# Two-layer trunk: attention, state-space and recurrent branches, then routed experts

A Trainium2 kernel in Tile, and a series of changes to it. Each change is traced through the code, then its result is given.

The kernel runs 256 tokens of width 1024 through two layers, each with a modulated norm, projections feeding an attention, a state-space and a recurrent branch, a merge and an output product, and then routed experts. `Ring` streams weight tiles in by DMA on the sync queue, `Job.prepare` splits each tile of the "feat", "tok", "branch" and "out" jobs into a high and a low F32R page, and `mm3` accumulates three products in PSUM. `Pages` counts 42 slots of tag "page"; many smaller tiles share tag "half", and PSUM has four "pm" and four "pside" banks. Branch work runs as Python generators in `Side`, advanced between the products of `go_on`. Tile derives the semaphores from the recorded reads and writes, and `first_part` of layer 0 also fixes the engines' order with `manual_schedule`.

## The inputs

The reference program's inputs, by name, type and shape:

~~~text
x: float32 [1, 256, 1024]
c: float32 [1, 1024]
positions: int32 [1, 256]
ada_w: float32 [2, 1024, 6144]
ada_b: float32 [2, 6144]
norm1_g: float32 [2, 1024]
norm2_g: float32 [2, 1024]
w_in: float32 [2, 1024, 16416]
ssd_conv_w: float32 [2, 4, 4096]
ssd_conv_b: float32 [2, 4096]
ssd_dt_bias: float32 [2, 32]
ssd_a_log: float32 [2, 32]
ssd_d: float32 [2, 32]
ssd_norm_g: float32 [2, 2048]
lru_conv_w: float32 [2, 4, 1280]
lru_conv_b: float32 [2, 1280]
lru_w_r: float32 [2, 16, 80, 80]
lru_b_r: float32 [2, 1280]
lru_w_i: float32 [2, 16, 80, 80]
lru_b_i: float32 [2, 1280]
lru_lambda: float32 [2, 1280]
w_br_attn: float32 [2, 512, 1024]
w_br_ssd: float32 [2, 2048, 1024]
w_br_lru: float32 [2, 1280, 1024]
w_out: float32 [2, 1024, 1024]
router_wg: float32 [2, 1024, 4]
router_bg: float32 [2, 4]
router_we: float32 [2, 1024, 4, 8]
router_be: float32 [2, 4, 8]
exp_w_gate: float32 [2, 32, 1024, 512]
exp_w_up: float32 [2, 32, 1024, 512]
exp_w_down: float32 [2, 32, 512, 1024]
final_g: float32 [1024]
~~~

## The kernel

This version passes the check below. Parts that the changes do not touch are left out, as marked.

~~~python
import math
from collections import deque
from contextlib import ExitStack, nullcontext
import numpy as np
import concourse.bass as bass
import concourse.tile as tile
from concourse import mybir
F32 = mybir.dt.float32
F32R = mybir.dt.float32r
I32 = mybir.dt.int32
AF = mybir.ActivationFunctionType
OP = mybir.AluOpType
AX = mybir.AxisListType
DEPTH = 2
EPS = 1e-6
NEG = -1e30
CAP = 64
N_PAGES, N_HALF = 42, 11
DENSE, BRANCH, OUT, MOE = (4, 8), (99, 9), (99, 4), (99, 0)
IF_AT, MOE_IF, MOE_CLAIM, MOE_LAST = 8, 6, 7, 3
LEAD, OUT_LEAD = 4, 3
Q0, K0, V0, Z0, X0, DT0, LG0, LX0, MG0 = 0, 1536, 3072, 4608, 6656, 10752, 10784, 12064, 13344
def _chunks():
    ch = []
    def put(kind, i, c0, n=512):
        ch.append((kind, i, [(c0, c0 + n)]))
    b0, c0 = X0 + 2048, X0 + 3072
    for s in range(2):
        put("B", s, b0 + 512 * s)
        put("C", s, c0 + 512 * s)
        put("X", 2 * s, X0 + 1024 * s)
        put("X", 2 * s + 1, X0 + 1024 * s + 512)
        for i in (2 * s, 2 * s + 1):
            put("z", i, Z0 + 512 * i)
    for g in range(3):
        put("v", g, V0 + 512 * g)
    for hp in range(4):
        for kind, base in (("q", Q0), ("k", K0)):
            ch.append((kind, hp, [(base + (8 * g + 2 * hp + j) * 64 + 32 * e, base + (8 * g + 2 * hp + j) * 64 + 32 * e + 32)
                                  for e in range(2) for g in range(3) for j in range(2)]))
    for n in range(2):
        put("m", (n, 1), MG0 + 1024 + 512 * n)
    put("lx", 0, LX0)
    put("lx", 1, LX0 + 512)
    ch.append(("lxg", 0, [(LX0 + 1024, LX0 + 1280), (LG0, LG0 + 256)]))
    put("lg", 0, LG0 + 256)
    put("lg", 1, LG0 + 768)
    for b in (0, 2):
        for n in range(2):
            put("m", (n, b), MG0 + 1024 * b + 512 * n)
    return ch
CHUNKS = _chunks()
CHUNK_W = [sum(hi - lo for lo, hi in pieces) for _, _, pieces in CHUNKS]
CHUNK_AT = [1024 * sum(CHUNK_W[:i]) for i in range(len(CHUNKS) + 1)]
def _straddles(i):
    return 0 < i < 10 and (128 * i) % 80 != 0
LRU_B = [0]
for _i in range(10):
    LRU_B.append(LRU_B[-1] + (4 if _straddles(_i) else 2))
_COLS = {}
_nc = 0
# ... lines 62 to 65 left out
NCOL = _nc
MODC = _COLS["cw"][0]
_CONST = {}
def _consts():
    i = np.arange(128)
    parts = []
    def put(name, a):
        off = sum(p.shape[1] for p in parts)
        _CONST[name] = (off, off + a.shape[1])
        parts.append(np.ascontiguousarray(a, dtype=np.float32))
# ... lines 76 to 93 left out
CONSTS = _consts()
EARLY = _CONST["mask"][0]
def bc(ap, shape):
    return ap.to_broadcast(shape)
class Pages:
    def __init__(self, pool, n):
        self.pool, self.n, self.live, self.on_free = pool, n, 0, None
    def get(self, shape, dtype, name):
        assert self.live < self.n, name
        self.live += 1
        return self.pool.tile(shape, dtype, name=name, tag="page")
    def free(self, n=1):
        self.live -= n
        if self.on_free:
            self.on_free()
class Ring:
    def __init__(self, nc, pages, loads):
        self.nc, self.pages, self.loads = nc, pages, deque(loads)
        self.ready = deque()
        self.reserve = 0
        self.ahead = 8
        pages.on_free = self.pump
        self.on = False
    def start(self):
        self.on = True
        self.pump()
    def pump(self):
        while self.on and self.loads and len(self.ready) < self.ahead and self.pages.live < self.pages.n - self.reserve:
            self.issue()
    def issue(self):
        shape, src = self.loads.popleft()
        t = self.pages.get(shape, F32, "w")
        self.last = self.nc.sync.dma_start(t, src).ins
        self.ready.append(t)
    def take(self):
        if not self.ready:
            self.issue()
        t = self.ready.popleft()
        self.pump()
        return t
class Side:
    def __init__(self):
        self.clock, self.threads = 0, []
    def add(self, gen):
        self.threads.append([self.clock, gen])
# ... lines 139 to 150 left out
    def drain(self, keep=0):
        while len(self.threads) > keep:
            self.tick(99)
def trunk(tc, a, out):
    nc = tc.nc
    ctx = ExitStack()
    with ctx:
        cpool = ctx.enter_context(tc.tile_pool(name="const", bufs=1))
        small = ctx.enter_context(tc.tile_pool(name="small", bufs=1))
        ppool = ctx.enter_context(tc.tile_pool(name="pages", bufs=N_PAGES))
        psum = ctx.enter_context(tc.tile_pool(name="ps", bufs=1, space=bass.MemoryType.PSUM))
        Trunk(tc, nc, a, out, cpool, small, ppool, psum).run()
class Trunk:
    def __init__(self, tc, nc, a, out, cpool, small, ppool, psum):
        self.tc, self.nc, self.a, self.out = tc, nc, a, out
        self.cpool, self.small, self.psum = cpool, small, psum
        self.pages = Pages(ppool, N_PAGES)
        self.side = Side()
        self.table_op = None
    def const(self, name):
        lo, hi = _CONST[name]
        return self.cn[:, lo:hi]
    def col(self, l, name):
        lo, hi = _COLS[name]
        if lo < MODC:
            return self.modc[:, l, lo:hi]
        assert l == self.cols_of
        return self.cols[:, lo - MODC:hi - MODC]
    def k(self, shape, name, bufs=2, dtype=F32):
        return self.small.tile(shape, dtype, name=name, tag=name, bufs=bufs)
    def half(self, shape, name, dtype=F32):
        return self.small.tile(shape, dtype, name=name, tag="half", bufs=N_HALF)
    def warm(self, f, after):
        t = self.k([128, 1], "warm", 1)
        self.act(t, after, f, scale=0.0)
    def pm(self):
        t = self.psum.tile([128, 512], F32, name="pm", tag="pm", bufs=4)
        return t
    def ps(self):
        t = self.psum.tile([128, 512], F32, name="pside", tag="pside", bufs=4)
        return t
    def after(self, ins):
        return self.tc.issue_after(ins) if ins else nullcontext()
    def mm(self, o, l, r, start=True, stop=True):
        return self.nc.tensor.matmul(o, l, r, start=start, stop=stop, skip_group_check=True)
    def mm3(self, o, lh, ll, rh, rl, start, stop):
        self.mm(o, lh, rh, start, False)
        self.mm(o, lh, rl, False, False)
        self.mm(o, ll, rh, False, stop)
    def tr(self, o, i):
        self.nc.tensor.transpose(o, i, self.ident)
    def act(self, o, i, f, chain=False, **kw):
        if not chain and f in (AF.Copy, AF.Identity, AF.Square):
            self.nc.scalar.activation(out=o, in_=i, func=f, **kw)
            return
        with self.after(self.table_op):
            self.table_op = self.nc.scalar.activation(out=o, in_=i, func=f, **kw).ins
    def copy(self, o, i):
        self.nc.scalar.activation(out=o, in_=i, func=AF.Copy)
    def tt(self, o, x, y, op):
        self.nc.vector.tensor_tensor(out=o, in0=x, in1=y, op=op)
    def ts(self, o, x, s1, op0, s2=None, op1=None):
        if op1 is None:
            self.nc.vector.tensor_scalar(o, x, s1, None, op0=op0)
        else:
            self.nc.vector.tensor_scalar(o, x, s1, s2, op0=op0, op1=op1)
    def stt(self, o, x, s, y, op0, op1):
        self.nc.vector.scalar_tensor_tensor(out=o, in0=x, scalar=s, in1=y, op0=op0, op1=op1)
    def rmax(self, o, x):
        self.nc.vector.tensor_reduce(out=o, in_=x, axis=AX.X, op=OP.max)
    def rsum(self, o, x):
        self.nc.vector.tensor_reduce(out=o, in_=x, axis=AX.X, op=OP.add)
    def split_act(self, hi, lo, src):
        self.copy(hi, src)
        self.tt(lo, src, hi.bitcast(F32), OP.subtract)
    def run(self):
        nc, a = self.nc, self.a
        self.cn = self.cpool.tile([128, CONSTS.shape[1]], F32, name="cn")
        self.modc = self.cpool.tile([128, DEPTH, MODC], F32, name="modc")
        self.x = [self.pages.get([128, 1024], F32, f"x{b}") for b in range(2)]
        cT = self.cpool.tile([128, 8], F32, name="cT")
        pos = self.cpool.tile([128, 2], I32, name="pos")
        nc.scalar.dma_start(cT, a["c"])
        for b in range(2):
            nc.scalar.dma_start(self.x[b], a["x"][b * 128:(b + 1) * 128])
        nc.scalar.dma_start(self.modc, a["modc"])
        nc.scalar.dma_start(self.cn[:, 0:EARLY], a["consts"][:, 0:EARLY])
        nc.gpsimd.dma_start(pos, a["positions"])
        self.load_cols(0)
        self.ident = self.const("ident")
        self.eps = self.cpool.tile([128, 1], F32, name="eps")
        nc.vector.memset(self.eps, EPS)
        self.ler = self.cpool.tile([128, 128], F32R, name="ler")
        self.oner = self.cpool.tile([128, 1], F32R, name="oner")
        self.gtr = self.cpool.tile([128, 128], F32R, name="gtr")
        self.acol = [self.cpool.tile([128, 32], F32, name=f"acol{l}") for l in range(DEPTH)]
        ca = self.k([128, 8], "ca", 1)
        self.act(ca, cT, AF.Silu)
        self.c32 = self.cpool.tile([128, 8, 32], F32, name="c32")
        self.ca = ca
        jobs = self.jobs = [self.layer_jobs(l) for l in range(DEPTH)]
        loads = []
        for l in range(DEPTH):
            for phase in jobs[l]:
                loads += [j.loads[q] for j, q in phase if q is not None]
# ... lines 256 to 266 left out
    def load_cols(self, l):
        self.cols = self.k([128, NCOL - MODC], "cols", 1)
        self.rows = self.k([128, 100], "rows", 1)
        self.nc.gpsimd.dma_start(self.cols, self.a["cols"][l])
        self.nc.gpsimd.dma_start(self.rows, self.a["rows"][l])
        self.cols_of = l
    def rope_tables(self, pos):
        nc = self.nc
        pf = self.k([128, 2], "pf", 1)
        nc.vector.tensor_copy(pf, pos)
        self.cos = self.cpool.tile([128, 2, 32], F32, name="cos")
        self.sin = self.cpool.tile([128, 2, 32], F32, name="sin")
        self.nsin = self.cpool.tile([128, 2, 32], F32, name="nsin")
        t = self.half([128, 2, 2, 32], "ang")
        ang, kk = t[:, 0], t[:, 1]
        for b in range(2):
            self.ts(ang[:, b], self.const("freq"), pf[:, b:b + 1], OP.mult)
        big = 12582912.0
        self.ts(kk, ang, 1.0 / (2 * math.pi), OP.mult, big, OP.add)
        self.ts(kk, kk, big, OP.subtract)
        c1 = 6.28125
        c2 = 0.0019350051879882812
        c3 = 2 * math.pi - c1 - c2
        for c in (c1, c2, c3):
            self.stt(ang, kk, -c, ang, OP.mult, OP.add)
        self.ts(ang, ang, math.pi - 1e-6, OP.min, -(math.pi - 1e-6), OP.max)
        self.act(self.sin, ang, AF.Sin)
        self.stt(kk, ang, -1.0, ang, OP.mult, OP.max)
        self.ts(kk, kk, -1.0, OP.mult, math.pi / 2, OP.add)
        self.act(self.cos, kk, AF.Sin)
        self.ts(self.nsin, self.sin, -1.0, OP.mult)
    def ada_job(self, l, n, kind, i):
        return Job(self, "ada", [([128, 2, 512], self.a["ada_w"][l, n, q]) for q in range(4)], (l, n, kind, i))
    def gate_page(self, l, i):
        g = self.gate[l, i] = self.pages.get([128, 1024], F32, "gate")
        src = self.a["ada_b"][l:l + 1, (2 + 3 * i) * 1024:(3 + 3 * i) * 1024]
        self.nc.gpsimd.dma_start(g, bass.AP(tensor=src.tensor, offset=src.offset, ap=[[0, 128], [1, 1024]]))
    def spread(self, p, row, start=True):
        self.mm(p, self.const("le")[0:1], row, start, True)
    def ada_finish(self, job):
# ... lines 307 to 325 left out
        if i < 8 or 16 <= i < 24:
            g = self.col(l, "n1" if i < 8 else "n2")[:, i % 8:i % 8 + 4]
            self.stt(o, o, 1.0, g, OP.add, OP.mult)
    def rstd(self, o, ss, n):
        self.act(o, ss, AF.Sqrt, scale=1.0 / n, bias=self.eps)
        self.nc.vector.reciprocal(o, o)
    def square(self, b, n, ss, junk):
        self.act(junk, self.x[b][:, 512 * n:512 * n + 512], AF.Square, accum_out=ss[:, n:n + 1])
        if n == 0:
            self.ts(ss[:, 0:1], ss[:, 0:1], 1.0 / 1024, OP.mult, EPS, OP.add)
    def rms(self, ss):
        r = self.k([128, 1], "rs", 4)
        self.act(r, ss[:, 1:2], AF.Sqrt, scale=1.0 / 1024, bias=ss[:, 0:1])
        self.nc.vector.reciprocal(r, r)
        return r
    def norm(self, b, junk):
        ss = self.k([128, 2], "ss", 4)
        for n in range(2):
            self.square(b, n, ss, junk[:, 512 * n:512 * n + 512])
        return self.rms(ss)
    def dense_claim(self):
        self.hT, self.hh, self.hl = [[self.pages.get([128, 4, 256], d, n) for h in range(2)]
                                     for n, d in (("hT", F32), ("hh", F32R), ("hl", F32R))]
    def dense_norm(self, l):
        self.dg = []
        for b in range(2):
            d = self.half([128, 128], "dg")
            self.ts(d, self.ident, self.norm(b, self.hh[b].rearrange("p k t -> p (k t)")), OP.mult)
            self.dg.append(d)
    def dense_x(self, h):
        for kp in (2 * h, 2 * h + 1):
            p = self.ps().rearrange("p (k t) -> p k t", k=2)
            for k in range(2):
                kc = 2 * kp + k
                for b in range(2):
                    self.mm(p[:, k, b * 128:(b + 1) * 128], self.x[b][:, kc * 128:(kc + 1) * 128], self.dg[b])
            self.dense_xT[kp] = p
    def dense_T(self, l, h):
        for i in range(2):
            s = slice(2 * i, 2 * i + 2)
            self.modulate(l, 0, 2 * h + i, self.dense_xT[2 * h + i])
            self.split_act(self.hh[h][:, s], self.hl[h][:, s], self.hT[h][:, s])
            self.prepare_to(2 * h + i + 1 if l else i + 1)
        self.pages.free()
    def modulate(self, l, which, kp, p):
        gs = self.acol[l][:, 16 * which:16 * which + 8]
        sh = self.acol[l][:, 16 * which + 8:16 * which + 16]
        for k in range(2):
            kc = 2 * kp + k
            o = self.hT[kc // 4][:, kc % 4]
            if k:
                self.act(o, p[:, k], AF.Identity, scale=gs[:, kc:kc + 1], bias=sh[:, kc:kc + 1])
            else:
                self.ts(o, p[:, k], gs[:, kc:kc + 1], OP.mult, sh[:, kc:kc + 1], OP.add)
    def x_T(self, kp, xn):
        p = self.ps().rearrange("p (k t) -> p k t", k=2)
        for k in range(2):
            kc = 2 * kp + k
            for b in range(2):
                self.tr(p[:, k, b * 128:(b + 1) * 128], xn[b][:, kc * 128:(kc + 1) * 128])
        return p
# ... lines 387 to 410 left out
    def layer_jobs(self, l):
# ... lines 412 to 418 left out
        for ci, (kind, i, _) in enumerate(CHUNKS):
# ... lines 420 to 431 left out
            if ci >= (2, 0)[l] and extra:
                main.append(extra.pop(0))
            if kind in ("lx", "lxg", "lg") and gates:
                main.append(gates.pop(0))
        assert not extra and not gates
        loads = []
        for h in range(2):
            for n in range(2):
                loads += [([128, 2, 512], a["w_out"][l, n, 2 * h + q]) for q in range(2)]
        main.append(Job(self, "out", loads, (l,)))
        seq = [(j, q) for j in main for q in range(len(j.loads))]
        if l:
            return [seq]
        c = [[(j, q) for q in range(4)] for j in [self.ada_job(0, n, "c", i) for i, n in ((0, 2), (8, 0), (4, 3), (12, 1))]]
        B, C, X = ([(j, q) for q in range(4)] for j in (main[0], main[1], main[2]))
        return [c[0] + c[1][:3] + [(lambda: self.dense_x(0), None)] + c[1][3:],
                B[:2] + C[:1] + c[2] + c[3][:1] + [(lambda: self.dense_x(1), None)] + c[3][1:] + C[1:2] + X[:2],
                B[2:] + C[2:] + X[2:] + seq[12:]]
    def first_part(self, phases):
        l = 0
        self.dense_norm(l)
        self.nc.vector.tensor_copy(self.c32, bc(self.ca[:, :, None], [128, 8, 32]))
        self.rope_tables(self.pos_in)
        self.nc.vector.tensor_copy(self.ler, self.const("le"))
        self.nc.vector.tensor_copy(self.gtr, self.const("gt"))
        self.nc.vector.tensor_copy(self.oner, self.const("ones"))
        self.begin(phases[0])
        self.go_on()
        self.ring.ahead, self.ring.reserve = DENSE
        self.begin(phases[1], 0)
        self.dense_T(l, 0)
        self.go_on()
    def layer(self, l, phases):
# ... lines 465 to 467 left out
        if l == 0:
            self.gate = {}
            E = mybir.EngineType
            with self.tc.manual_schedule(engines={E.PE, E.Activation, E.DVE, E.Pool}):
                self.first_part(phases)
        else:
            self.dense_norm(l)
            for h in range(2):
                self.dense_x(h)
        if l == 0:
            self.begin(phases[-1], 0)
        self.ring.ahead, self.ring.reserve = DENSE
        for h in range(1 - l, 2):
            self.dense_T(l, h)
        self.go_on()
        self.moe(l)
    def begin(self, jobs, lead=LEAD):
        self.seq, self.split_to = jobs, 0
        self.prepare_to(lead)
    def prepare_to(self, n):
        while self.split_to < min(n, len(self.seq)):
            j, q = self.seq[self.split_to]
            if q is not None:
                j.prepare(q)
            self.split_to += 1
    def go_on(self):
        pend = None
        for i, (j, q) in enumerate(self.seq):
            if q is None:
                j()
                continue
            if q == 0 and j.kind == "tok" and j.arg[1] == "m" and j.arg[2][1] != 1:
                self.ring.ahead, self.ring.reserve = BRANCH
            if j.kind == "out":
                self.ring.ahead, self.ring.reserve = OUT
                if q == 0:
                    self.xnh, self.xnl = [[self.pages.get([128, 1024], F32R, n) for b in range(2)] for n in ("xnh", "xnl")]
            self.prepare_to(i + (OUT_LEAD if j.kind == "out" else LEAD) + 1)
            j.product(q)
            if pend is not None:
                pend.finish()
                pend = None
            if q == len(j.loads) - 1:
                pend = j
            self.side.tick()
        if pend is not None:
            pend.finish()
        self.side.drain()
# ... lines 516 to 530 left out
    def layer_start(self, l):
        self.xbc, self.yT, self.merged, self.rot = {}, {}, {}, {}
        self.lx, self.lg, self.vt = {}, {}, {}
        self.attn_left = 4
        self.ssd_done, self.rz = 0, None
        self.dt = None
    def dt_start(self, l, bank):
        t = self.half([128, 256], "dtT")
        self.copy(t, bank[:, 0:256])
        self.side.add(self.dt_part(l, t))
# ... lines 541 to 569 left out
    def chunk_done(self, job):
        l, kind, i = job.arg
        B = job.banks
# ... lines 573 to 622 left out
    def conv(self, o, src, w, b):
        self.act(o, src, AF.Identity, scale=w[:, 3:4], bias=b)
        for s in (1, 2, 3):
            self.stt(o[:, s:], src[:, :256 - s], w[:, 3 - s:4 - s], o[:, s:], OP.mult, OP.add)
    def rope(self, src, b):
        o = self.half([128, 6, 2, 32], "rot")
        t = self.half([128, 6, 2, 32], "rott")
        s4 = src[:, 0:384].rearrange("p (e h f) -> p e h f", e=2, h=6)
        self.tt(o.rearrange("p h e f -> p e h f"), s4, bc(self.cos[:, b][:, None, None, :], [128, 2, 6, 32]), OP.mult)
        self.tt(t[:, :, 0], s4[:, 1], bc(self.nsin[:, b][:, None, :], [128, 6, 32]), OP.mult)
        self.tt(t[:, :, 1], s4[:, 0], bc(self.sin[:, b][:, None, :], [128, 6, 32]), OP.mult)
        self.tt(o, o, t, OP.add)
        return o
    def attn_pair(self, l, hp):
        yield 1
        T = {}
# ... lines 639 to 661 left out
        for gs in ((0, 1), (2,)):
            pb = [self.ps(), self.ps()]
            n, lo = 256 * len(gs), 256 * gs[0]
            for i, g in enumerate(gs):
                for j in range(2):
                    self.mm(pb[j][:, 256 * i:256 * i + 256], q[sl[j], g, 128:256], k[sl[j], g])
            for j in range(2):
                self.stt(Pb[j][:, lo:lo + n], pb[j][:, 0:n], 0.125, self.const("mask")[:, lo:lo + n], OP.mult, OP.add)
        self.pages.free(2)
        for j in range(2):
            self.rmax(mx[:, 1, j:j + 1], Pb[j])
        self.ts(mx, mx, -1.0, OP.mult)
        yield 1
        P = [[Pa[:, j], Pb[j]] for j in range(2)]
        for j in range(2):
            for b in range(2):
                self.act(P[j][b], P[j][b], AF.Exp, bias=mx[:, b, j:j + 1], accum_out=den[:, b, j:j + 1])
        self.nc.vector.reciprocal(den, den)
        for j in range(2):
            for b in range(2):
                self.act(P[j][b], P[j][b], AF.Copy, scale=den[:, b, j:j + 1])
        yield 3
        if 0 not in self.rot:
            self.rot[0] = (self.pages.get([128, 4, 256], F32R, "yah"), self.pages.get([128, 4, 256], F32R, "yal"))
        py = self.ps()
        for g in range(3):
            t = self.pages.get([128, 2, 384], F32, "PT")
            for j in range(2):
                p = self.ps()
                self.tr(p[:, 0:128], Pa[:, j, g * 128:(g + 1) * 128])
                for c in range(2):
                    self.tr(p[:, 128 + 128 * c:256 + 128 * c], Pb[j][:, g * 256 + c * 128:g * 256 + c * 128 + 128])
                self.copy(t[:, j], p[:, 0:384])
            v = self.vt[g]
            for c, o, s in ((0, py[:, 0:256], slice(0, 256)), (1, py[:, 128:256], slice(256, 384))):
                for j in range(2):
                    h = 2 * hp + j
                    self.mm(o[64 * j:64 * j + 64], v[:, c, 64 * h:64 * h + 64], t[:, j, s], g == 0 and c == 0, g == 2 and c == 1)
            self.pages.free()
        self.pages.free(3)
        hi, lo = self.rot[0]
        self.split_act(hi[:, hp], lo[:, hp], py[:, 0:256])
        self.attn_left -= 1
        if not self.attn_left:
            self.pages.free(3)
            self.yT[0] = ([hi], [lo])
    def ssd_groups(self, l, groups):
        yield 1
        while self.dt is None:
            yield 1
        for g in groups:
            yield from self.ssd_group(l, g)
        self.pages.free(2)
    def ssd_group(self, l, g):
        Bt = self.xbc["B", g // 4][:, g % 4]
        Ct = self.xbc["C", g // 4][:, g % 4]
        X = self.xbc["X", g // 2]
# ... lines 719 to 721 left out
        R = []
# ... lines 723 to 726 left out
        L = self.pages.get([128, 2, 4, 128], F32, "L")
        D = self.pages.get([128, 1024], F32, "D")
# ... lines 729 to 749 left out
        E = D[:, 768:1024].rearrange("p (j t) -> p j t", j=2)
# ... lines 751 to 773 left out
        self.tt(xt, xt, E, OP.add)
        self.pages.free(2)
        self.ssd_done += 1
    def gate_z(self, l, i, z):
        while self.ssd_done < 2 * i + 2:
            yield 1
        y = self.xbc["X", i]
        self.act(z, z, AF.Silu)
# ... lines 782 to 784 left out
        lo = self.pages.get([128, 4, 256], F32R, "yzl")
        for t in range(4):
            c = self.col(l, "sn")[:, 4 * i + t:4 * i + t + 1]
            self.act(hi[:, t], y[:, t], AF.Copy, scale=c)
            self.stt(lo[:, t], y[:, t], c, hi[:, t].bitcast(F32), OP.mult, OP.subtract)
        if i == 0:
            self.tt(self.zsum, z[:, 0:2], z[:, 2:4], OP.add)
        else:
            for h in range(2):
                self.tt(self.zsum, self.zsum, z[:, 2 * h:2 * h + 2], OP.add)
        self.pages.free(2)
        hs, ls = self.zT
        hs.append(hi)
        ls.append(lo)
        if i == 3:
            self.yT[1] = self.zT
            yield 5
            rz = self.k([128, 2], "rz", 2)
            p = self.ps()
            for b in range(2):
                for t in range(2):
                    self.mm(p[:, b:b + 1], self.zsum[:, t, b * 128:(b + 1) * 128], self.const("ones"), t == 0, t == 1)
            self.rstd(rz, p[:, 0:2], 2048)
            self.rz = rz
    def third(self, u, name, dtype=F32):
        return self.pages.get([128, 4, 256], dtype, name) if u < 2 else self.half([128, 2, 256], name, dtype)
    def lru_gates(self, l, part, w):
        if part == 0:
            self.lr, self.li, self.lt = [[self.third(u, n) for u in range(3)] for n in ("lr", "li", "lt")]
            self.lp = {}
        def x(i):
            return self.lx[i // 4][:, i % 4]
        def done(i):
            p = self.lp.pop(i)
            r, ig = self.lr[i // 4][:, i % 4], self.li[i // 4][:, i % 4]
            self.act(r, p[:, 0], AF.Sigmoid, bias=self.col(l, "lbr")[:, i:i + 1])
            self.act(ig, p[:, 1], AF.Sigmoid, bias=self.col(l, "lbi")[:, i:i + 1])
            self.act(self.lt[i // 4][:, i % 4], r, AF.Tanh, scale=self.k8[:, 0, i:i + 1])
            self.tt(ig, ig, x(i), OP.mult)
        for i in (2 * part, 2 * part + 1):
# ... lines 825 to 829 left out
            if off:
                for g in range(2):
                    wo = w[:, b0 + 2 * g + 1]
                    self.mm(p[0:64, g], wo[:, 0:64], x(i - 1), False, True)
                    self.mm(self.lp[i - 1][64:128, g], wo[:, 64:128], x(i), False, True)
            if i:
                done(i - 1)
        if i == 9:
            done(9)
            self.pages.free(2)
            self.side.add(self.lru(l))
    def lru(self, l):
        sizes = [4, 4, 2]
        rp, ip, tp = self.lr, self.li, self.lt
        yield 5
        for u in range(3):
            for t in range(sizes[u]):
                i = 4 * u + t
                self.act(rp[u][:, t], rp[u][:, t], AF.Exp, scale=self.k8[:, 1, i:i + 1])
            sq = self.third(u, "lsq")
            self.act(sq, rp[u], AF.Square)
            self.stt(tp[u], sq, 1.0, tp[u], OP.add, OP.mult)
            if u < 2:
                self.pages.free()
                yield 1
        for u in range(3):
            self.act(tp[u], tp[u], AF.Sqrt)
        yield 1
        his, los = [], []
        for u in range(4):
            if u:
                self.copy(his[-1], tp[u - 1])
            if u < 3:
                self.tt(ip[u], ip[u], tp[u], OP.mult)
                for t in range(sizes[u]):
                    self.nc.vector.tensor_tensor_scan(tp[u][:, t], rp[u][:, t], ip[u][:, t], 0.0, OP.mult, OP.add)
                self.tt(tp[u], tp[u], self.lg[u], OP.mult)
                his.append(self.third(u, "ylh", F32R))
                los.append(self.third(u, "yll", F32R))
            yield 1
            if u:
                self.tt(los[u - 1], tp[u - 1], his[u - 1].bitcast(F32), OP.subtract)
                if u < 3:
                    self.pages.free(4)
        self.yT[2] = (his, los)
    def wait(self, b):
        while b not in self.yT:
            self.side.tick(99)
        return self.yT[b]
    def branch_done(self, job):
        l, n, b = job.arg
        B = job.banks
        while self.rz is None:
# ... lines 883 to 886 left out
        for t in range(2):
            if b == 1:
                self.stt(mg[:, t], B[t], self.rz[:, t:t + 1], self.sg[:, t], OP.mult, OP.mult)
            else:
                self.tt(self.sg[:, t], B[t], self.sg[:, t], OP.mult)
                self.tt(mg[:, t], mg[:, t], self.sg[:, t], OP.add)
        self.pages.free()
        if n == 1:
            self.pages.free(2 * min(len(self.yT[b][0]), 2 if b == 2 else 4))
        if b == 2:
            hi = self.pages.get([128, 4, 256], F32R, "mgh")
            lo = self.pages.get([128, 4, 256], F32R, "mgl")
            for u in range(2):
                p = self.ps()
                for t in range(2):
# ... lines 902 to 905 left out
                self.split_act(hi[:, 2 * u:2 * u + 2], lo[:, 2 * u:2 * u + 2], p3)
            self.pages.free()
            self.yT[3 + n] = ([hi], [lo])
            if n == 1:
                self.warm(AF.Sqrt, mg[:, 1, 0:1])
                self.pages.free(4)
    def out_half(self, job, n):
        g = self.gate[job.arg[0], 0]
# ... lines 914 to 923 left out
    def out_done(self, job):
        self.out_half(job, 1)
        self.pages.free(5)
    def expert_loads(self, l):
        a, out = self.a, []
        for i in range(16):
            for w, nq in (("exp_g", 4), ("exp_u", 4), ("exp_d", 4)):
                for q in range(nq):
                    for e in (2 * i, 2 * i + 1):
                        out.append(([128, 2, 512], a[w][l, e, q]))
        return out
    def route(self, l, r):
        nc = self.nc
        R = self.half([128, 8, 64], "route")
# ... lines 938 to 964 left out
        def experts():
            yield from first_max(o1, le, m1, self.const("w8"), 8, 8)
            self.stt(lx, o1, -3e38, le, OP.mult, OP.add)
            yield
            yield from first_max(o2, lx, m2, self.const("w8"), 8, 8)
        def groups():
            yield from first_max(oh, gl, m, self.const("w4"), 2, 4)
            self.tt(eg, gl, bc(m, [128, 2, 4]), OP.subtract)
            yield
            self.act(eg, eg, AF.Exp)
            yield
            self.rsum(pg, eg)
            yield
# ... lines 978 to 983 left out
        A = self.k([128, 2, 4, 8], "rA", 1, F32R)
# ... lines 985 to 1012 left out
        def rest():
            self.stt(self.wo, self.pos, float(CAP) + 0.5, W, OP.is_gt, OP.mult)
            self.rmax(mf, p3[:, 0:32])
            nc.vector.tensor_copy(self.most, mf)
        return rest
    def moe(self, l):
# ... lines 1019 to 1031 left out
        def gather(j):
            S = self.half([128, 2, 4, 64], "S", F32R)
# ... lines 1034 to 1050 left out
        def ways_back(j):
# ... lines 1052 to 1056 left out
            ST = self.half([128, 2, 2, 128], "ST", F32R)
# ... lines 1058 to 1085 left out
        def turn(av):
            p = self.ps()
            for k in range(4):
                self.tr(p[:, k * 128:(k + 1) * 128], av[:, k * 128:(k + 1) * 128])
            aT = self.half([128, 4, 128], "eaT")
            self.copy(aT.rearrange("p k s -> p (k s)"), p)
            return aT
        def down_part(i, aT, last=False):
            yh, yl = ye
            ws = st[i // 2][2][:, i % 2:i % 2 + 1]
            for n in range(2):
                p = self.pm()
                for q in range(2):
                    wa, wb = ring.take(), ring.take()
                    for k in range(2):
                        kc = 2 * q + k
                        for e, wt in ((0, wa), (1, wb)):
                            self.mm(p[64 * e:64 * e + 64], aT[:, kc, 64 * e:64 * e + 64], wt[:, k], kc == 0, kc == 3)
                    pages.free(2)
                sl = slice(512 * n, 512 * n + 512)
                yt = self.half([128, 512], "yt")
                self.stt(yt, p, ws, g2[:, sl], OP.mult, OP.mult)
                self.split_act(yh[:, sl], yl[:, sl], yt)
                if last:
                    combine(i, n)
        def combine(i, n):
            ST = st[i // 2][1]
            sl = slice(512 * n, 512 * n + 512)
            for b in range(2):
                p = self.ps()
                self.mm(p, ST[:, i % 2, b], ye[0][:, sl], True, False)
                self.mm(p, ST[:, i % 2, b], ye[1][:, sl], False, True)
                self.tt(self.x[b][:, sl], self.x[b][:, sl], p, OP.add)
        xe = [pages.get([128, 4, 256], F32, "xe") for h in range(2)]
        ye = [pages.get([128, 1024], F32R, n) for n in ("yeh", "yel")]
# ... lines 1121 to 1124 left out
        for i in range(16):
# ... lines 1126 to 1143 left out
            elif i + 1 < 16:
                gather(i // 2 + 1)
            if i == 14 and l + 1 == DEPTH:
                self.final_gain()
            if i == 14 and l + 1 < DEPTH:
                self.dense_claim()
            if i == 14:
                ring.reserve = MOE_LAST
            if i == 2 and l + 1 < DEPTH:
                self.load_cols(l + 1)
            down_part(i, aT, i == 15)
            if i == 15 and l + 1 < DEPTH:
                self.begin(self.jobs[l + 1][-1], 2)
        pages.free(9)
    def overflow(self, l):
        nc, tc, a = self.nc, self.tc, self.a
        flag = nc.values_load(self.most[0:1, 0:1], min_val=0, max_val=256)
        with tc.If(flag > CAP):
            hT = self.hT = [self.pages.get([128, 4, 256], F32, "hT") for h in range(2)]
            ow = [self.pages.get([128, 2, 512], F32, "ow") for q in range(4)]
            for kp in range(4):
                p = self.ps().rearrange("p (k t) -> p k t", k=2)
                for k in range(2):
                    fs = slice((2 * kp + k) * 128, (2 * kp + k) * 128 + 128)
                    for b in range(2):
                        for i, part in enumerate((self.xnh, self.xnl)):
                            self.mm(p[:, k, b * 128:(b + 1) * 128], part[b][:, fs].bitcast(F32), self.ident, i == 0, i == 1)
                self.modulate(l, 1, kp, p)
            with tc.For_i(0, 32, 1) as e:
                self.table_op = None
                pw = {}
                for w in ("exp_g", "exp_u"):
                    pw[w] = [self.pm(), self.pm()]
                    for q in range(4):
                        t = ow[q]
                        nc.sync.dma_start(t, a[w][l, bass.ds(e, 1), q].rearrange("o p k n -> (o p) k n"))
                        for k in range(2):
                            kc = 2 * q + k
                            for b in range(2):
                                self.mm(pw[w][b], hT[kc // 4][:, kc % 4, b * 128:(b + 1) * 128], t[:, k], kc == 0, kc == 7)
                aT = []
                for b in range(2):
                    av = self.half([128, 512], "oa")
                    self.act(av, pw["exp_g"][b], AF.Silu)
                    self.tt(av, av, pw["exp_u"][b], OP.mult)
                    p = self.ps()
                    for k in range(4):
                        self.tr(p[:, k * 128:(k + 1) * 128], av[:, k * 128:(k + 1) * 128])
                    t = self.half([128, 4, 128], "oaT")
                    self.copy(t.rearrange("p k s -> p (k s)"), p)
                    aT.append(t)
                for n in range(2):
                    pd = [self.pm(), self.pm()]
                    for q in range(2):
                        t = ow[2 * n + q]
                        nc.sync.dma_start(t, a["exp_d"][l, bass.ds(e, 1), 2 * n + q].rearrange("o p k n -> (o p) k n"))
                        for k in range(2):
                            kc = 2 * q + k
                            for b in range(2):
                                self.mm(pd[b], aT[b][:, kc], t[:, k], kc == 0, kc == 3)
                    sl = slice(512 * n, 512 * n + 512)
                    for b in range(2):
                        t = self.half([128, 512], "oy")
                        self.tt(t, pd[b], self.gate[l, 1][:, sl], OP.mult)
                        self.stt(self.x[b][:, sl], t, self.wo[:, b, bass.ds(e, 1)], self.x[b][:, sl], OP.mult, OP.add)
            self.pages.free(6)
    def final_gain(self):
        fg = self.fg = self.pages.get([128, 1024], F32, "fg")
        self.nc.gpsimd.dma_start(fg[0:1], self.a["final_g"])
        for n in range(2):
            p, sl = self.ps(), slice(512 * n, 512 * n + 512)
            self.spread(p, fg[0:1, sl])
            self.copy(fg[:, sl], p)
    def final(self):
        nc, fg = self.nc, self.fg
        for b in range(2):
            o = self.pages.get([128, 1024], F32, "o")
            r = self.norm(b, o)
            for n in range(2):
                sl = slice(512 * n, 512 * n + 512)
                self.stt(o[:, sl], self.x[b][:, sl], r, fg[:, sl], OP.mult, OP.mult)
                nc.sync.dma_start(self.out[b * 128:(b + 1) * 128, sl], o[:, sl])
class Job:
    def __init__(self, T, kind, loads, arg, width=512):
        self.T, self.kind, self.loads, self.arg, self.width = T, kind, loads, arg, width
        self.hl = {}
    def prepare(self, q):
        T = self.T
        w = T.ring.take()
        if self.kind in ("ada", "lru", "dt"):
            self.hl[q] = w
            return
        shape = self.loads[q][0]
        hi = T.pages.get(shape, F32R, "wh")
        lo = T.pages.get(shape, F32R, "wl")
        T.copy(hi, w)
        eng = T.nc.gpsimd if q % 2 and self.kind == "feat" and self.arg[1] in ("B", "C", "X") else T.nc.vector
        eng.tensor_tensor(out=lo, in0=w, in1=hi.bitcast(F32), op=OP.subtract)
        T.pages.free()
        self.hl[q] = (hi, lo)
    def product(self, q):
        T, nq = self.T, len(self.loads)
        if self.kind == "lru":
            T.lru_gates(self.arg[0], q, self.hl.pop(q))
            T.pages.free()
            return
        if self.kind == "ada":
            if q == 0:
                self.banks = [T.ps() if self.arg[0] == T.l == 0 and self.arg[2] == "c" and self.arg[3] < 16 else T.pm()]
            p, w = self.banks[0], self.hl[q]
            for k in range(2):
                kc = 2 * q + k
                r, j = divmod(kc, 4)
                T.mm(p[32 * j:32 * j + 32], T.c32[:, kc], w[:, k], r == 0, r == 1)
            T.pages.free()
            return
        if self.kind == "dt":
# ... lines 1261 to 1294 left out
        else:
            if q == 0:
                self.banks = [T.pm(), T.pm()]
            for b in range(2):
                bs = slice(b * 128, b * 128 + 128)
                for k in range(2):
# ... lines 1301 to 1303 left out
                    else:
                        yh, yl = T.wait(self.arg[2])
                    T.mm3(self.banks[b][:, 0:self.width], yh[kc // 4][:, kc % 4, bs], yl[kc // 4][:, kc % 4, bs], hi[:, k], lo[:, k],
                          kc == 0, kc == 2 * nq - 1)
        T.pages.free(2)
    def finish(self):
        T = self.T
        if self.kind in ("lru", "dt"):
            return
        {"ada": T.ada_finish, "tok": T.chunk_done, "feat": T.chunk_done, "branch": T.branch_done,
         "out": T.out_done}[self.kind](self)
def _tiles(w, rows, n):
    lead = w.shape[:-2]
    k = len(lead)
    w = w.reshape(lead + (rows // 256, 2, 128, n, 512))
    return np.ascontiguousarray(w.transpose(tuple(range(k)) + (k + 3, k, k + 2, k + 1, k + 4)))
def lay_out(inp):
    L = DEPTH
    f = {k: np.asarray(v) for k, v in inp.items()}
    def cols(v):
        return v.reshape(L, -1, 128).transpose(0, 2, 1)
# ... lines 1325 to 1373 left out
def kernel(**inputs):
# ... lines 1375 to 1378 left out
    for name, arr in lay_out(inputs).items():
        arrays[f"in_{name}_dram"] = arr
        args[name] = nc.dram_tensor(f"in_{name}_dram", arr.shape, mybir.dt.from_np(arr.dtype), kind="ExternalInput").ap()
    out = nc.dram_tensor("out_0_dram", (256, 1024), F32, kind="ExternalOutput").ap()
# ... lines 1383 to 1387 left out
~~~

## The check

Each version is built for the chip and then run in the instruction-level simulator with its race detector on. The run must end, and the outputs must be finite and agree with the reference within bounds. A version can fail by a data race (a PSUM bank conflict among them), a semaphore race, a deadlock, NaN or inf, wrong values, a read of memory that it has not written, or a refusal by the build. The simulator fills memory that was never written with NaN and refuses most reads of bytes that still belong to an earlier tile. Tile gives a tile its slot at its first write; tiles of one tag take their slots in the order in which the code first writes them, while other ready work may be reordered; a deadlock over slots is found when the kernel is built.

## Change 1, to the kernel above

~~~diff
--- before.py
+++ after.py
@@ -234,7 +234,6 @@
         for b in range(2):
             nc.scalar.dma_start(self.x[b], a["x"][b * 128:(b + 1) * 128])
         nc.scalar.dma_start(self.modc, a["modc"])
-        nc.scalar.dma_start(self.cn[:, 0:EARLY], a["consts"][:, 0:EARLY])
         nc.gpsimd.dma_start(pos, a["positions"])
         self.load_cols(0)
         self.ident = self.const("ident")
@@ -841,7 +840,6 @@
     def lru(self, l):
         sizes = [4, 4, 2]
         rp, ip, tp = self.lr, self.li, self.lt
-        yield 5
         for u in range(3):
             for t in range(sizes[u]):
                 i = 4 * u + t
@@ -851,26 +849,27 @@
             self.stt(tp[u], sq, 1.0, tp[u], OP.add, OP.mult)
             if u < 2:
                 self.pages.free()
-                yield 1
+            yield 1
         for u in range(3):
             self.act(tp[u], tp[u], AF.Sqrt)
         yield 1
+        for u in range(3):
+            self.tt(ip[u], ip[u], tp[u], OP.mult)
+        yield 1
         his, los = [], []
-        for u in range(4):
-            if u:
-                self.copy(his[-1], tp[u - 1])
-            if u < 3:
-                self.tt(ip[u], ip[u], tp[u], OP.mult)
-                for t in range(sizes[u]):
-                    self.nc.vector.tensor_tensor_scan(tp[u][:, t], rp[u][:, t], ip[u][:, t], 0.0, OP.mult, OP.add)
-                self.tt(tp[u], tp[u], self.lg[u], OP.mult)
-                his.append(self.third(u, "ylh", F32R))
-                los.append(self.third(u, "yll", F32R))
+        for u in range(3):
+            for t in range(sizes[u]):
+                self.nc.vector.tensor_tensor_scan(tp[u][:, t], rp[u][:, t], ip[u][:, t], 0.0, OP.mult, OP.add)
+            self.tt(tp[u], tp[u], self.lg[u], OP.mult)
             yield 1
-            if u:
-                self.tt(los[u - 1], tp[u - 1], his[u - 1].bitcast(F32), OP.subtract)
-                if u < 3:
-                    self.pages.free(4)
+            hi, lo = self.third(u, "ylh", F32R), self.third(u, "yll", F32R)
+            self.copy(hi, tp[u])
+            yield 1
+            self.tt(lo, tp[u], hi.bitcast(F32), OP.subtract)
+            his.append(hi)
+            los.append(lo)
+            if u < 2:
+                self.pages.free(4)
         self.yT[2] = (his, los)
     def wait(self, b):
         while b not in self.yT:
@@ -1237,8 +1236,7 @@
         hi = T.pages.get(shape, F32R, "wh")
         lo = T.pages.get(shape, F32R, "wl")
         T.copy(hi, w)
-        eng = T.nc.gpsimd if q % 2 and self.kind == "feat" and self.arg[1] in ("B", "C", "X") else T.nc.vector
-        eng.tensor_tensor(out=lo, in0=w, in1=hi.bitcast(F32), op=OP.subtract)
+        T.tt(lo, w, hi.bitcast(F32), OP.subtract)
         T.pages.free()
         self.hl[q] = (hi, lo)
     def product(self, q):
~~~

The change drops the DMA of `consts` columns `0:EARLY` into `self.cn`, regroups the passes of `lru` with different yields, and puts every weight-split subtraction of `prepare` on the vector engine. Two things are to be checked: whether every column of `self.cn` is written before `self.ident` and other constants are read, and whether `lru` frees pages only after the last access to the tiles they count.

`_CONST` records each constant's columns, and `EARLY = _CONST["mask"][0]` is the column where the mask starts, so `0:EARLY` holds the constants put in front of it. The removed `nc.scalar.dma_start(self.cn[:, 0:EARLY], a["consts"][:, 0:EARLY])` is their load, and the diff sets no write in its place. `first_part` then reads constants as views of `self.cn`: `dense_norm` scales `self.ident`, `rope_tables` takes `freq`, and three copies take `le`, `gt` and `ones`. Tile makes a read wait for a recorded write; here that write is gone, so the read proceeds on bytes that were never stored.

In `lru`, the page of `sq` is freed behind the `stt` that reads it. `self.pages.free(4)` counts `rp[u]`, `ip[u]`, `tp[u]` and `self.lg[u]`; the scans, the product with `self.lg[u]` and `self.tt(lo, tp[u], hi.bitcast(F32), OP.subtract)` all precede it. These frees hold, but `first_part` of layer 0 comes earlier and stops on unwritten columns of `cn`.

Verdict: it reads memory that it has not written, or goes out of bounds.

Result: the version read memory that it had not written, or went out of bounds.

~~~text
RuntimeError: Attempt to read data for sbuf tensor cn_67 (id: 6) accessed memory that's uninitialized
~~~

## Change 2, to the kernel above

~~~diff
--- before.py
+++ after.py
@@ -231,10 +231,10 @@
         cT = self.cpool.tile([128, 8], F32, name="cT")
         pos = self.cpool.tile([128, 2], I32, name="pos")
         nc.scalar.dma_start(cT, a["c"])
+        nc.scalar.dma_start(self.cn[:, 0:EARLY], a["consts"][:, 0:EARLY])
         for b in range(2):
             nc.scalar.dma_start(self.x[b], a["x"][b * 128:(b + 1) * 128])
         nc.scalar.dma_start(self.modc, a["modc"])
-        nc.scalar.dma_start(self.cn[:, 0:EARLY], a["consts"][:, 0:EARLY])
         nc.gpsimd.dma_start(pos, a["positions"])
         self.load_cols(0)
         self.ident = self.const("ident")
@@ -360,12 +360,38 @@
                 for b in range(2):
                     self.mm(p[:, k, b * 128:(b + 1) * 128], self.x[b][:, kc * 128:(kc + 1) * 128], self.dg[b])
             self.dense_xT[kp] = p
+    def dense_late(self, n):
+        if n == 0:
+            self.ssn = [self.k([128, 2], "ss", 4) for b in range(2)]
+        for b in range(2):
+            self.square(b, n, self.ssn[b], self.hh[b].rearrange("p k t -> p (k t)")[:, 512 * n:512 * n + 512])
+        for kp in (2 * n, 2 * n + 1):
+            self.late_xT[kp] = self.x_T(kp, self.x)
+    def dense_scale(self):
+        p = self.ps()
+        for b in range(2):
+            d = self.half([128, 128], "dg")
+            self.ts(d, self.ident, self.rms(self.ssn[b]), OP.mult)
+            self.mm(p[:, b * 128:(b + 1) * 128], bc(self.const("ones"), [128, 128]), d)
+        self.rt = self.half([128, 256], "rt")
+        self.nc.vector.tensor_copy(self.rt, p[:, 0:256])
+    def dense_T_late(self, l, h):
+        gs, sh = self.acol[l][:, 0:8], self.acol[l][:, 8:16]
+        for i in range(2):
+            for k in range(2):
+                kc = 4 * h + 2 * i + k
+                t, hi, lo = (page[h][:, kc % 4] for page in (self.hT, self.hh, self.hl))
+                self.stt(t, self.late_xT[2 * h + i][:, k], gs[:, kc:kc + 1], self.rt, OP.mult, OP.mult)
+                self.act(hi, t, AF.Identity, bias=sh[:, kc:kc + 1])
+                self.stt(lo, t, sh[:, kc:kc + 1], hi.bitcast(F32), OP.add, OP.subtract)
+            self.prepare_to(2 * h + i + 1)
+        self.pages.free()
     def dense_T(self, l, h):
         for i in range(2):
             s = slice(2 * i, 2 * i + 2)
             self.modulate(l, 0, 2 * h + i, self.dense_xT[2 * h + i])
             self.split_act(self.hh[h][:, s], self.hl[h][:, s], self.hT[h][:, s])
-            self.prepare_to(2 * h + i + 1 if l else i + 1)
+            self.prepare_to(i + 1)
         self.pages.free()
     def modulate(self, l, which, kp, p):
         gs = self.acol[l][:, 16 * which:16 * which + 8]
@@ -449,8 +475,8 @@
                 B[2:] + C[2:] + X[2:] + seq[12:]]
     def first_part(self, phases):
         l = 0
+        self.nc.vector.tensor_copy(self.c32, bc(self.ca[:, :, None], [128, 8, 32]))
         self.dense_norm(l)
-        self.nc.vector.tensor_copy(self.c32, bc(self.ca[:, :, None], [128, 8, 32]))
         self.rope_tables(self.pos_in)
         self.nc.vector.tensor_copy(self.ler, self.const("le"))
         self.nc.vector.tensor_copy(self.gtr, self.const("gt"))
@@ -471,14 +497,15 @@
             with self.tc.manual_schedule(engines={E.PE, E.Activation, E.DVE, E.Pool}):
                 self.first_part(phases)
         else:
-            self.dense_norm(l)
-            for h in range(2):
-                self.dense_x(h)
+            self.dense_scale()
         if l == 0:
             self.begin(phases[-1], 0)
         self.ring.ahead, self.ring.reserve = DENSE
-        for h in range(1 - l, 2):
-            self.dense_T(l, h)
+        if l == 0:
+            self.dense_T(l, 1)
+        else:
+            for h in range(2):
+                self.dense_T_late(l, h)
         self.go_on()
         self.moe(l)
     def begin(self, jobs, lead=LEAD):
@@ -1108,6 +1135,12 @@
                 self.split_act(yh[:, sl], yl[:, sl], yt)
                 if last:
                     combine(i, n)
+                    if l + 1 < DEPTH:
+                        if n == 0:
+                            self.late_xT = {}
+                        self.dense_late(n)
+                    else:
+                        self.final_half(n)
         def combine(i, n):
             ST = st[i // 2][1]
             sl = slice(512 * n, 512 * n + 512)
@@ -1214,15 +1247,25 @@
             p, sl = self.ps(), slice(512 * n, 512 * n + 512)
             self.spread(p, fg[0:1, sl])
             self.copy(fg[:, sl], p)
+    def final_half(self, n):
+        if n == 0:
+            self.o = [self.pages.get([128, 1024], F32, "o") for b in range(2)]
+            self.ssn = [self.k([128, 2], "ss", 4) for b in range(2)]
+        sl = slice(512 * n, 512 * n + 512)
+        for b in range(2):
+            self.square(b, n, self.ssn[b], self.half([128, 512], "sq"))
+        for b in range(2):
+            self.tt(self.o[b][:, sl], self.x[b][:, sl], self.fg[:, sl], OP.mult)
     def final(self):
-        nc, fg = self.nc, self.fg
-        for b in range(2):
-            o = self.pages.get([128, 1024], F32, "o")
-            r = self.norm(b, o)
+        for b in range(2):
+            r = self.rms(self.ssn[b])
             for n in range(2):
-                sl = slice(512 * n, 512 * n + 512)
-                self.stt(o[:, sl], self.x[b][:, sl], r, fg[:, sl], OP.mult, OP.mult)
-                nc.sync.dma_start(self.out[b * 128:(b + 1) * 128, sl], o[:, sl])
+                o = self.o[b][:, 512 * n:512 * n + 512]
+                if b:
+                    self.ts(o, o, r, OP.mult)
+                else:
+                    self.act(o, o, AF.Copy, scale=r)
+                self.nc.sync.dma_start(self.out[b * 128:(b + 1) * 128, 512 * n:512 * n + 512], o)
 class Job:
     def __init__(self, T, kind, loads, arg, width=512):
         self.T, self.kind, self.loads, self.arg, self.width = T, kind, loads, arg, width
~~~

The change issues the early `consts` DMA sooner, splits the second layer's input norm and the final norm by column half into the last expert pair, and applies the second layer's row scale later through `rt`. Two things are to be checked: whether `dense_scale` can get a `pside` bank while `late_xT` holds its tiles, and whether each half of `self.x` is final when `dense_late` or `final_half` reads it.

Tag "pside" has `bufs=4`, and each tile is [128, 512] F32, one 2 KiB bank as the Trainium skill's page "PSUM — Partial Sum Buffer" gives it. `dense_late(0)` and `dense_late(1)` each call `x_T` twice, so `late_xT` ends up holding four "pside" tiles. Their readers are the lines `self.stt(t, self.late_xT[2 * h + i][:, k], gs[:, kc:kc + 1], self.rt, OP.mult, OP.mult)` in `dense_T_late`. Before those, `dense_scale` takes `p = self.ps()`, a fifth tile, first written by its `mm`.

That `mm` needs a slot, and 4 of 4 are held. A slot is released only after its `stt` readers. Each `stt` waits for `self.rt`, which `self.nc.vector.tensor_copy(self.rt, p[:, 0:256])` writes. That copy waits for the `mm`, and the circle is closed.

`combine(i, n)` adds into columns `512 * n` to `512 * n + 511` of both `self.x[b]` directly before `dense_late(n)` or `final_half(n)`. Both read those same columns, so Tile orders them behind the add. The bank alone deadlocks the build.

Verdict: it deadlocks.

Result: the version deadlocked.

~~~text
DeadlockException: Deadlock detected!
Tile pside_9290 (needed by I-9296, InstMatmult from kernel.py::195) is waiting for a slot of tag 'pside' (without tag= or offset=, a tile's tag is its name) of pool 'ps' (bufs=4); all of that tag's slots are held by pside_9217, pside_9222, pside_9258, pside_9263.
If the tiles on a line above must be live at the same time, raise bufs= for their tag or give some of them another tag.
  line 1426, in kernel: with tile.TileContext(nc) as tc:
~~~

## Change 3, to the kernel above

~~~diff
--- before.py
+++ after.py
@@ -1237,8 +1237,7 @@
         hi = T.pages.get(shape, F32R, "wh")
         lo = T.pages.get(shape, F32R, "wl")
         T.copy(hi, w)
-        eng = T.nc.gpsimd if q % 2 and self.kind == "feat" and self.arg[1] in ("B", "C", "X") else T.nc.vector
-        eng.tensor_tensor(out=lo, in0=w, in1=hi.bitcast(F32), op=OP.subtract)
+        T.tt(lo, w, hi.bitcast(F32), OP.subtract)
         T.pages.free()
         self.hl[q] = (hi, lo)
     def product(self, q):
~~~

The change issues the subtraction that forms `lo` in `Job.prepare` on the vector engine for every job that reaches it, where some odd-numbered feature loads used GpSimd. Two things are to be checked: whether the vector order fixed by `manual_schedule` in `first_part` leaves no circular wait with the other engines, and whether each `lo` is complete before `mm3` reads it and before the page of `w` is reused.

In `prepare` the code order is `T.ring.take()`, the copy on Activation, then the subtraction; in `go_on`, `self.prepare_to(...)` stands in front of `j.product(q)`. Each data edge therefore runs from earlier to later code. Slot edges do too: `get` asserts `self.live < self.n` with 42 slots, `w` is freed behind the subtraction, and `wh` and `wl` are freed by `T.pages.free(2)` behind the products. Under `manual_schedule` the vector engine receives the moved subtraction at its own place in the code. The four listed engines then follow one common order there, in which every wait points backwards, and outside it the earliest instruction not yet issued waits only for code in front of it, so no circle forms.

`hl[q]` hands `lo` to `mm3`. Tile records the write of `lo` and makes the matmuls wait for it on whichever engine it runs. The release of `w` depends on all its accessors, the copy and the subtraction among them, so the next write into that slot follows both. `w` and `hi` are 128-partition tiles that start in the same quadrant, so the subtraction cannot be the first instruction of the hang in the Trainium skill's page "VectorE: DVE Perf Modes", and Tile makes later vector instructions that could hang wait for any instruction that is. Operands, operation and output dtype are unchanged.

Verdict: it passes the check.

Result: the version passed the check.

## Change 4, to the kernel above

~~~diff
--- before.py
+++ after.py
@@ -234,7 +234,6 @@
         for b in range(2):
             nc.scalar.dma_start(self.x[b], a["x"][b * 128:(b + 1) * 128])
         nc.scalar.dma_start(self.modc, a["modc"])
-        nc.scalar.dma_start(self.cn[:, 0:EARLY], a["consts"][:, 0:EARLY])
         nc.gpsimd.dma_start(pos, a["positions"])
         self.load_cols(0)
         self.ident = self.const("ident")
@@ -360,12 +359,38 @@
                 for b in range(2):
                     self.mm(p[:, k, b * 128:(b + 1) * 128], self.x[b][:, kc * 128:(kc + 1) * 128], self.dg[b])
             self.dense_xT[kp] = p
+    def dense_late(self, n):
+        if n == 0:
+            self.ssn = [self.k([128, 2], "ss", 4) for b in range(2)]
+        for b in range(2):
+            self.square(b, n, self.ssn[b], self.hh[b].rearrange("p k t -> p (k t)")[:, 512 * n:512 * n + 512])
+        for kp in (2 * n, 2 * n + 1):
+            self.late_xT[kp] = self.x_T(kp, self.x)
+    def dense_scale(self):
+        p = self.pm()
+        for b in range(2):
+            d = self.half([128, 128], "dg")
+            self.ts(d, self.ident, self.rms(self.ssn[b]), OP.mult)
+            self.mm(p[:, b * 128:(b + 1) * 128], bc(self.const("ones"), [128, 128]), d)
+        self.rt = self.half([128, 256], "rt")
+        self.nc.vector.tensor_copy(self.rt, p[:, 0:256])
+    def dense_T_late(self, l, h):
+        gs, sh = self.acol[l][:, 0:8], self.acol[l][:, 8:16]
+        for i in range(2):
+            for k in range(2):
+                kc = 4 * h + 2 * i + k
+                t, hi, lo = (page[h][:, kc % 4] for page in (self.hT, self.hh, self.hl))
+                self.stt(t, self.late_xT[2 * h + i][:, k], gs[:, kc:kc + 1], self.rt, OP.mult, OP.mult)
+                self.act(hi, t, AF.Identity, bias=sh[:, kc:kc + 1])
+                self.stt(lo, t, sh[:, kc:kc + 1], hi.bitcast(F32), OP.add, OP.subtract)
+            self.prepare_to(2 * h + i + 1)
+        self.pages.free()
     def dense_T(self, l, h):
         for i in range(2):
             s = slice(2 * i, 2 * i + 2)
             self.modulate(l, 0, 2 * h + i, self.dense_xT[2 * h + i])
             self.split_act(self.hh[h][:, s], self.hl[h][:, s], self.hT[h][:, s])
-            self.prepare_to(2 * h + i + 1 if l else i + 1)
+            self.prepare_to(i + 1)
         self.pages.free()
     def modulate(self, l, which, kp, p):
         gs = self.acol[l][:, 16 * which:16 * which + 8]
@@ -449,8 +474,8 @@
                 B[2:] + C[2:] + X[2:] + seq[12:]]
     def first_part(self, phases):
         l = 0
+        self.nc.vector.tensor_copy(self.c32, bc(self.ca[:, :, None], [128, 8, 32]))
         self.dense_norm(l)
-        self.nc.vector.tensor_copy(self.c32, bc(self.ca[:, :, None], [128, 8, 32]))
         self.rope_tables(self.pos_in)
         self.nc.vector.tensor_copy(self.ler, self.const("le"))
         self.nc.vector.tensor_copy(self.gtr, self.const("gt"))
@@ -471,14 +496,15 @@
             with self.tc.manual_schedule(engines={E.PE, E.Activation, E.DVE, E.Pool}):
                 self.first_part(phases)
         else:
-            self.dense_norm(l)
-            for h in range(2):
-                self.dense_x(h)
+            self.dense_scale()
         if l == 0:
             self.begin(phases[-1], 0)
         self.ring.ahead, self.ring.reserve = DENSE
-        for h in range(1 - l, 2):
-            self.dense_T(l, h)
+        if l == 0:
+            self.dense_T(l, 1)
+        else:
+            for h in range(2):
+                self.dense_T_late(l, h)
         self.go_on()
         self.moe(l)
     def begin(self, jobs, lead=LEAD):
@@ -1108,6 +1134,12 @@
                 self.split_act(yh[:, sl], yl[:, sl], yt)
                 if last:
                     combine(i, n)
+                    if l + 1 < DEPTH:
+                        if n == 0:
+                            self.late_xT = {}
+                        self.dense_late(n)
+                    else:
+                        self.final_half(n)
         def combine(i, n):
             ST = st[i // 2][1]
             sl = slice(512 * n, 512 * n + 512)
@@ -1214,15 +1246,25 @@
             p, sl = self.ps(), slice(512 * n, 512 * n + 512)
             self.spread(p, fg[0:1, sl])
             self.copy(fg[:, sl], p)
+    def final_half(self, n):
+        if n == 0:
+            self.o = [self.pages.get([128, 1024], F32, "o") for b in range(2)]
+            self.ssn = [self.k([128, 2], "ss", 4) for b in range(2)]
+        sl = slice(512 * n, 512 * n + 512)
+        for b in range(2):
+            self.square(b, n, self.ssn[b], self.half([128, 512], "sq"))
+        for b in range(2):
+            self.tt(self.o[b][:, sl], self.x[b][:, sl], self.fg[:, sl], OP.mult)
     def final(self):
-        nc, fg = self.nc, self.fg
-        for b in range(2):
-            o = self.pages.get([128, 1024], F32, "o")
-            r = self.norm(b, o)
+        for b in range(2):
+            r = self.rms(self.ssn[b])
             for n in range(2):
-                sl = slice(512 * n, 512 * n + 512)
-                self.stt(o[:, sl], self.x[b][:, sl], r, fg[:, sl], OP.mult, OP.mult)
-                nc.sync.dma_start(self.out[b * 128:(b + 1) * 128, sl], o[:, sl])
+                o = self.o[b][:, 512 * n:512 * n + 512]
+                if b:
+                    self.ts(o, o, r, OP.mult)
+                else:
+                    self.act(o, o, AF.Copy, scale=r)
+                self.nc.sync.dma_start(self.out[b * 128:(b + 1) * 128, 512 * n:512 * n + 512], o)
 class Job:
     def __init__(self, T, kind, loads, arg, width=512):
         self.T, self.kind, self.loads, self.arg, self.width = T, kind, loads, arg, width
~~~

The change removes the DMA of `consts` columns `0:EARLY`, splits the second layer's input norm and the final norm by column half into the last expert pair, and applies the second layer's scale through `rt`. Two things are to be checked: whether `dense_scale` can get its `pm` bank while `late_xT` holds `pside` tiles, and whether all columns of `self.cn` are written before `self.ident` is read.

`late_xT` takes four tiles of tag "pside", all of its `bufs=4`. `dense_scale` takes `p = self.pm()` from tag "pm", which has four banks of its own. In `down_part` a "pm" tile is last read by the `stt` into `yt`, which needs nothing from `late_xT`. The `mm` into `p` therefore gets a bank, `self.rt` is copied from it, and the `stt` lines of `dense_T_late` can then release "pside". This place holds.

`EARLY = _CONST["mask"][0]`, so columns `0:EARLY` of `self.cn` hold the constants put in front of the mask. `nc.scalar.dma_start(self.cn[:, 0:EARLY], a["consts"][:, 0:EARLY])` loaded them; the diff deletes it and adds no other write. Layer 0's `first_part` reads constants at once: `self.ts(d, self.ident, ...)` in `dense_norm`, `freq` in `rope_tables`, then copies of `le`, `gt` and `ones`. With that write gone there is nothing for the reads to wait for, and they meet bytes of `cn` that were never stored. This comes a whole layer before `dense_scale` runs.

Verdict: it reads memory that it has not written, or goes out of bounds.

Result: the version read memory that it had not written, or went out of bounds.

~~~text
RuntimeError: Attempt to read data for sbuf tensor cn_67 (id: 6) accessed memory that's uninitialized
~~~
